# A change to a kernel

A Trainium2 kernel in Tile. Each change is traced through the code before it is run; then its result is given, and at the end why.

## The inputs

From the reference program:

~~~python
D_MODEL = 4096
BATCH = 1
SEQ = 256
DEPTH = 1
N_META = 16
ATTN_HEADS = 16
HEAD_DIM = 128
D_ATTN = ATTN_HEADS * HEAD_DIM
D_CONV = D_MODEL - D_ATTN
CONV_GROUPS = 16
CONV_WIDTH = 3
D_MIX = D_ATTN + D_CONV
D_IN = 4 * D_ATTN + 4 * D_CONV
Q_BLOCK = 128
EPS = 1e-6
kernel_name = "hymba_stickbreak_shortconv_hybrid"
_drawn_inputs = setup_inputs
def setup_inputs(seed: int = 0) -> dict:
    key = jax.random.key(seed)
    ks = jax.random.split(key, 10)
    f32 = jnp.float32
    x = jax.random.normal(ks[0], (BATCH, SEQ, D_MODEL), f32)
    meta_tokens = jax.random.normal(ks[1], (N_META, D_MODEL), f32)
    norm_g = 1.0 + 0.01 * jax.random.normal(ks[2], (DEPTH, D_MODEL), f32)
    w_in = jax.random.normal(ks[3], (DEPTH, D_MODEL, D_IN), f32) * (D_MODEL ** -0.5)
    conv_w = jax.random.normal(ks[4], (DEPTH, CONV_WIDTH, D_CONV), f32) * (CONV_WIDTH ** -0.5)
    attn_norm_g = 1.0 + 0.01 * jax.random.normal(ks[5], (DEPTH, D_ATTN), f32)
    conv_norm_g = 1.0 + 0.01 * jax.random.normal(ks[6], (DEPTH, D_CONV), f32)
    w_out = jax.random.normal(ks[7], (DEPTH, D_MIX, D_MODEL), f32) * (D_MIX ** -0.5)
    final_norm_g = 1.0 + 0.01 * jax.random.normal(ks[8], (D_MODEL,), f32)
    return {"x": x, "meta_tokens": meta_tokens, "norm_g": norm_g, "w_in": w_in,
            "conv_w": conv_w, "attn_norm_g": attn_norm_g, "conv_norm_g": conv_norm_g,
            "w_out": w_out, "final_norm_g": final_norm_g}
def setup_inputs(seed=0):
    import zlib
    import numpy as np
    out = dict(_drawn_inputs(seed))
    spreads = {}
    factors = {'norm_g': 4.176, 'attn_norm_g': 8.0, 'conv_norm_g': 8.0, 'final_norm_g': 5.659}
    for name, (base, spread) in spreads.items():
        noise = np.random.default_rng([zlib.crc32(name.encode()), seed]).standard_normal(out[name].shape)
        drawn = base * np.exp(spread * noise) if base else spread * noise
        out[name] = __import__('jax').numpy.asarray(drawn.astype(out[name].dtype))
    for name, factor in factors.items():
        out[name] = (out[name] * factor).astype(out[name].dtype)
    return out
~~~

## The kernel

This version passes the check below.

~~~python
import math
from contextlib import ExitStack
import concourse.bass as bass
import concourse.tile as tile
from concourse import mybir
from concourse._compat import with_exitstack
F32 = mybir.dt.float32
F32R = mybir.dt.float32r
I32 = mybir.dt.int32
AF = mybir.ActivationFunctionType
ALU = mybir.AluOpType
AX = mybir.AxisListType
P = 128
D = 4096
KC = D // P
SEQ = 256
META = 16
L = SEQ + META
XROW = 320
HEADS = 16
UNITS = 32
UNITS_PER = 16
GROUPS = 8
EPS = 1e-6
ZW = 416
NEG = -1.0e30
SEED = float(0x5F1FFFF9)
NA = 2.38924456
NB = 0.703952253
RS = -0.375 * NB
WARM = 10
LOADS, SPLITS, RING = 8, 5, 6
SJ = (4, 6, 8, 10, 12, 14)
OUT_ORDER = (0, 1, 2, 3, 8, 4, 9, 5, 10, 6, 11, 7, 12, 13, 14, 15)
OUT_SJ = (8, 9, 10, 11, 12, 13)
def seven(g, j):
    return j in (OUT_SJ if g >= GROUPS else SJ if g else ())
G0, CW0, AG0, CG0, NPAR = 0, 32, 80, 96, 112
@with_exitstack
def kernel_body(ctx, tc, xt, xin, xm, par, fg, w1, w2, out):
    nc = tc.nc
    const = ctx.enter_context(tc.tile_pool(name="const", bufs=1))
    wk = ctx.enter_context(tc.tile_pool(name="wk", bufs=1))
    wp = ctx.enter_context(tc.tile_pool(name="wp", bufs=4))
    wp.tile([P, 56], F32, name="pad_w", bufs=1)
    wk.tile([P, 16], F32, name="pad_wk")
    pp = ctx.enter_context(tc.tile_pool(name="pp", bufs=1, space=bass.MemoryType.PSUM))
    dp = ctx.enter_context(tc.tile_pool(name="dp", bufs=1, space=bass.MemoryType.DRAM))
    turn = [0]
    hd = {}
    def bank(nm, i=None):
        if i is None:
            i = turn[0] % 8 if "all" in hd else 4 + turn[0] % 4
            turn[0] += 1
        return pp.tile([P, 512], F32, tag=f"b{i}", name=nm)
    ones = wk.tile([P, P], F32, tag="zl", name="ones")
    nc.vector.memset(ones, 1.0 / P)
    warm = bank("warm")
    for _ in range(WARM):
        nc.tensor.matmul(out=warm[:, :P], lhsT=ones, rhs=ones, start=True, stop=True)
    pt = const.tile([P, NPAR], F32, name="pt")
    nc.sync.dma_start(out=pt, in_=par)
    pieces = []
    ends = {}
    fin = {}
    ms = [("m", g) for g in range(GROUPS - 1)]
    for g in range(GROUPS):
        for j in range(KC // 2):
            pieces += [(q, g, j) for q in ("ABTU" if seven(g, j) else "AB")]
            if g == 0 and 4 <= j < 13:
                pieces.append(("x", j - 4))
        fin[g] = len(pieces) - 1
        for u, b in ((0, 0), (0, 1), (1, 0), (1, 1), (0, 2), (0, 3), (1, 2), (1, 3)):
            for kc in range(4):
                pieces.append(("p", (2 * g + u, b), kc))
            ends.setdefault(g, []).append(len(pieces) - 1)
            if g == GROUPS - 1 and b == 2 + u:
                pieces += ms[2 * u:2 * u + 2]
    n1 = len(pieces)
    for g in range(GROUPS, GROUPS + 3):
        for at_, j in enumerate(OUT_ORDER):
            for q in "ABTU" if seven(g, j) else "AB":
                pieces.append((q, g, j))
                if g == GROUPS and (at_, q) in ((2, "A"), (3, "A"), (9, "A")):
                    pieces.append(ms[{2: 4, 3: 5, 9: 6}[at_]])
        fin[g] = len(pieces) - 1
    for nb in range(6, 9):
        for kc in range(16 if nb < 7 else 8):
            pieces.append(("o", nb, kc))
    n = len(pieces)
    where, c1, c2 = {}, 0, 0
    for i, p in enumerate(pieces):
        if p[0] in "pAB" and i < n1:
            where[i] = w1[c1]
            c1 += 1
        elif p[0] in "ABo":
            where[i] = w2[c2]
            c2 += 1
    mixd = [dp.tile([P, 4, SEQ], F32, name=f"mixd{g}") for g in range(GROUPS - 1)]
    ident = const.tile([P, P], F32, name="ident")
    nc.vector.memset(ident, 0.0)
    nc.gpsimd.affine_select(out=ident, in_=ident, pattern=[[-1, P]], compare_op=ALU.not_equal, fill=1.0,
                            base=0, channel_multiplier=1)
    eight = const.tile([P, META], F32, name="eight")
    nc.vector.memset(eight, 1.0)
    nc.gpsimd.affine_select(out=eight, in_=eight, pattern=[[-8, META]], compare_op=ALU.is_ge, fill=0.0,
                            base=0, channel_multiplier=1)
    nc.gpsimd.affine_select(out=eight, in_=eight, pattern=[[8, META]], compare_op=ALU.is_ge, fill=0.0,
                            base=7, channel_multiplier=-1)
    at = const.tile([P, 4 * P], F32, name="at")
    nc.vector.memset(at[:, :P], 0.0)
    a3 = const.tile([META, P], F32, name="a3")
    nc.vector.memset(a3, 0.0)
    zmask = const.tile([P, L], F32, name="zmask")
    nc.vector.memset(zmask, 0.0)
    nc.gpsimd.affine_select(out=zmask[:, L - P:], in_=zmask[:, L - P:], pattern=[[-1, P]],
                            compare_op=ALU.is_gt, fill=NEG, base=0, channel_multiplier=1)
    one = const.tile([P, 1], F32, name="one")
    nc.vector.memset(one, 1.0)
    half = const.tile([P, 1], F32, name="half")
    nc.vector.memset(half, 0.5)
    rstd = const.tile([P, L], F32, name="rstd")
    rt = const.tile([P, 2], F32, name="rt")
    rq = const.tile([P, 2], F32, name="rq")
    rt2 = const.tile([P, 2], F32, name="rt2")
    fac = const.tile([P, 8], F32, name="fac")
    sq9 = const.tile([P, 9], F32, name="sq9")
    def rsqrt_raw(src, n, eps, x, y, t):
        v = nc.vector
        v.tensor_scalar(out=x, in0=src, scalar1=eps, scalar2=None, op0=ALU.add)
        v.tensor_scalar(out=y.bitcast(I32), in0=x.bitcast(I32), scalar1=-0.5, scalar2=SEED,
                        op0=ALU.mult, op1=ALU.add)
        v.tensor_tensor(out=t, in0=y, in1=y, op=ALU.mult)
        v.tensor_tensor(out=t, in0=t, in1=x, op=ALU.mult)
        v.scalar_tensor_tensor(out=y, in0=t, scalar=-NA, in1=y, op0=ALU.add, op1=ALU.mult)
        v.scalar_tensor_tensor(out=t, in0=y, scalar=NB * NB, in1=y, op0=ALU.mult, op1=ALU.mult)
        v.tensor_tensor(out=t, in0=t, in1=x, op=ALU.mult)
        v.scalar_tensor_tensor(out=t, in0=t, scalar=-10.0 / 3.0, in1=t, op0=ALU.add, op1=ALU.mult)
        v.scalar_tensor_tensor(out=y, in0=t, scalar=5.0, in1=y, op0=ALU.add, op1=ALU.mult)
        return y
    def small(nm):
        return [wk.tile([P, 4], F32, tag=f"sm{i}", name=f"{nm}{i}") for i in range(3)]
    xctx = ExitStack()
    xp = xctx.enter_context(tc.tile_pool(name="xp", bufs=1, side="right"))
    xs = [xp.tile([P, 4, 2, XROW], F32R, name=f"xs{j}") for j in range(8)]
    xp.tile([P, 40], F32, name="pad_x")
    sctx = ExitStack()
    sp = sctx.enter_context(tc.tile_pool(name="sp", bufs=1))
    S = {j: sp.tile([P, 2, 4, P], F32R, name=f"sum{j}") for j in SJ}
    xr = {}
    def load_x(j, parts=1):
        t = wk.tile([P, 2, L], F32, tag="cb" if j % 2 else "cq", name=f"xr{j}")
        for i in range(parts):
            c = slice(2 * i // parts, 2 * (i + 1) // parts)
            nc.sync.dma_start(out=t[:, c, :], in_=xt[:, 2 * j + c.start:2 * j + c.stop, :])
        xr[j] = t
    def prep_x(j, parts=1):
        t = xr.pop(j)
        x = xs[j // 2][:, 2 * (j % 2):2 * (j % 2) + 2, :, :L]
        for i in range(2):
            g = pt[:, G0 + 2 * j + i:G0 + 2 * j + i + 1]
            if i or parts == 2:
                nc.vector.tensor_scalar(out=t[:, i, :], in0=t[:, i, :], scalar1=g, scalar2=None, op0=ALU.mult)
            else:
                nc.scalar.mul(out=t[:, i, :], in_=t[:, i, :], mul=g)
            if parts == 2:
                nc.scalar.copy(out=x[:, i, 0, :], in_=t[:, i, :])
                nc.vector.tensor_tensor(out=x[:, i, 1, :], in0=t[:, i, :], in1=x[:, i, 0, :].bitcast(F32), op=ALU.subtract)
        if parts == 1:
            nc.scalar.copy(out=x[:, :, 0, :], in_=t)
            nc.vector.tensor_tensor(out=x[:, :, 1, :], in0=t, in1=x[:, :, 0, :].bitcast(F32), op=ALU.subtract)
        if j in SJ:
            token_sums(S[j], t[:, :, META:], j)
    def token_sums(dst, t, j):
        a11, a21 = t[:, 0, :P], t[:, 0, P:]
        a12, a22 = t[:, 1, :P], t[:, 1, P:]
        f = wk.tile([P, 4, P], F32, tag="u2", name=f"sf{j}", bufs=2)
        v = nc.gpsimd
        v.tensor_tensor(out=f[:, 0, :], in0=a21, in1=a22, op=ALU.subtract)
        v.tensor_tensor(out=f[:, 2, :], in0=a11, in1=a21, op=ALU.subtract)
        v.tensor_tensor(out=f[:, 1, :], in0=f[:, 0, :], in1=a11, op=ALU.subtract)
        v.tensor_tensor(out=f[:, 3, :], in0=a12, in1=f[:, 1, :], op=ALU.add)
        nc.scalar.copy(out=dst[:, 0], in_=f)
        nc.vector.tensor_tensor(out=dst[:, 1], in0=f, in1=dst[:, 0].bitcast(F32), op=ALU.subtract)
    mixh, mixl = [], []
    def open_mix(g0):
        if g0 == 0:
            sctx.close()
        mixp = ctx.enter_context(tc.tile_pool(name=f"mixp{g0}", bufs=1))
        mixh.extend(mixp.tile([P, 4, SEQ], F32R, name=f"mixh{g}") for g in range(g0, g0 + 4))
        mixl.extend(mixp.tile([P, 4, SEQ], F32R, name=f"mixl{g}") for g in range(g0, g0 + 4))
    raws, splits, S2 = {}, {}, {}
    def load(i):
        p = pieces[i]
        if p[0] in "TU":
            return
        if p[:2] == ("A", 0) and p[2] > 0:
            load_x(p[2])
        t = wp.tile([P, 1024], F32, tag="raw", name=f"raw{i}", bufs=5)
        raws[i] = t
        if p[0] == "x":
            if p[1] < 8:
                r, c = divmod(p[1], 4)
                nc.sync.dma_start(out=t, in_=xin[r * P:(r + 1) * P, c * 1024:(c + 1) * 1024])
            else:
                nc.sync.dma_start(out=t[:, :512], in_=xm)
        elif p[0] == "m":
            nc.sync.dma_start(out=t.rearrange("p (a b) -> p a b", a=4), in_=mixd[p[1]])
        elif i < 2:
            for h in range(2):
                nc.sync.dma_start(out=t[:, 512 * h:512 * h + 512], in_=where[i][:, 512 * h:512 * h + 512])
                if i == 0 and h == 0:
                    nc.sync.dma_start(out=xr[0][:, 1:, :], in_=xt[:, 1:2, :])
        else:
            nc.sync.dma_start(out=t, in_=where[i])
    sums = {}
    def split(i):
        p = pieces[i]
        if p[:2] == ("A", 0):
            prep_x(p[2], 2 if p[2] == 0 else 1)
        parts = 2 if i < 2 else 1
        if p[0] == "x":
            t = raws.pop(i)
            w = 1024 if p[1] < 8 else 512
            nc.scalar.activation(out=t[:, :w], in_=t[:, :w], func=AF.Square, accum_out=sq9[:, p[1]:p[1] + 1])
            return
        if p[0] == "m":
            t = raws.pop(i).rearrange("p (a b) -> p a b", a=4)
            h, lo = mixh[p[1]], mixl[p[1]]
            nc.scalar.copy(out=h, in_=t)
            nc.vector.tensor_tensor(out=lo, in0=t, in1=h.bitcast(F32), op=ALU.subtract)
            for q in range(2):
                j = 2 * p[1] + q
                if j in OUT_SJ:
                    if j < 12:
                        S2[j] = fgs["pool"].tile([P, 2, 4, P], F32R, tag=f"keep{j - 8}", name=f"osum{j}")
                    else:
                        S2[j] = wk.tile([P, 2, 4, P], F32R, tag="cq" if j == 12 else "cb", name=f"osum{j}")
                    token_sums(S2[j], t[:, 2 * q:2 * q + 2], f"o{j}")
            return
        t = sums.pop(p) if p[0] in "TU" else raws.pop(i)
        two = p[0] in "AB" and seven(p[1], p[2])
        w = 512 if two and p[0] == "B" else 1024
        if n - 8 <= i < n - RING:
            h, lo = (fgs["pool"].tile([P, 1024], F32R, tag=f"keep{2 * (i - n + 8) + q}", name=f"keep{i}_{q}")
                     for q in range(2))
        else:
            h = wp.tile([P, 1024], F32R, tag="wh", name=f"wh{i}", bufs=RING)
            lo = wp.tile([P, 1024], F32R, tag="wl", name=f"wl{i}", bufs=RING)
        for q in range(parts):
            c = slice(q * w // parts, (q + 1) * w // parts)
            nc.scalar.copy(out=h[:, c], in_=t[:, c])
            nc.vector.tensor_tensor(out=lo[:, c], in0=t[:, c], in1=h[:, c].bitcast(F32), op=ALU.subtract)
        splits[i] = (h, lo)
        if two and p[0] == "A":
            sums[p] = t
        elif two:
            a = sums.pop(("A",) + p[1:])
            s = wp.tile([P, 1024], F32, tag="tt", name=f"t{i}", bufs=1)
            for q in range(2):
                c = slice(512 * q, 512 * q + 512)
                nc.vector.tensor_tensor(out=s[:, c], in0=a[:, c], in1=t[:, 512:], op=ALU.add)
            nc.vector.tensor_tensor(out=a[:, 512:], in0=a[:, 512:], in1=s[:, :512], op=ALU.add)
            nc.vector.tensor_tensor(out=a[:, :512], in0=t[:, :512], in1=a[:, 512:], op=ALU.add)
            sums[("T",) + p[1:]], sums[("U",) + p[1:]] = s, a
    psum = {}
    def mm_k(ps, b, k, h, lo):
        x = xs[k // 4][:, k % 4, :, :L]
        s = 0 if b < 2 else META - 2
        o = ps[:, s:L]
        nc.tensor.matmul(out=o, lhsT=h, rhs=x[:, 0, s:], start=k == 0, stop=False)
        nc.tensor.matmul(out=o, lhsT=h, rhs=x[:, 1, s:], start=False, stop=False)
        nc.tensor.matmul(out=o, lhsT=lo, rhs=x[:, 0, s:], start=False, stop=k == KC - 1)
    def mm_p(key, j, a, h, lo):
        o = psum[key]
        last = left[key] == 1
        nc.tensor.matmul(out=o, lhsT=a[1], rhs=h, start=key not in begun, stop=False)
        begun.add(key)
        nc.tensor.matmul(out=o, lhsT=a[0], rhs=h, start=False, stop=False)
        nc.tensor.matmul(out=o, lhsT=a[0], rhs=lo, start=False, stop=last)
        left[key] -= 1
    begun, left = set(), {}
    D11, D12, D21, D22, P1, P5, P7, P6 = range(8)
    USES = {"A": (P1, D12), "B": (D11,), "T": (P5, P7), "U": (D21, P6)}
    def works(i):
        _, g, j = pieces[i]
        lo_, hi_ = slice(0, 512), slice(512, 1024)
        def a(t, kk):
            k = 2 * j + kk
            if g >= GROUPS:
                return [m[k // 4][:, k % 4, t * P:(t + 1) * P] for m in (mixh, mixl)]
            return [xs[k // 4][:, k % 4, q, META + t * P:META + (t + 1) * P] for q in range(2)]
        if not seven(g, j):
            return {"A": ((D11, a(0, 0), lo_), (D21, a(1, 0), lo_), (D12, a(0, 1), hi_), (D22, a(1, 1), hi_)),
                    "B": ((D11, a(0, 1), lo_), (D21, a(1, 1), lo_), (D12, a(0, 0), hi_), (D22, a(1, 0), hi_))}
        def s(q):
            t = (S2 if g >= GROUPS else S)[j]
            return [t[:, 0, q - 1], t[:, 1, q - 1]]
        return {"A": ((P1, a(0, 0), lo_), (D12, s(4), hi_)), "B": ((D11, a(0, 1), lo_),),
                "T": ((P5, s(1), lo_), (P7, s(3), hi_)), "U": ((D21, a(1, 1), lo_), (P6, s(2), hi_))}
    for q, g, j in (p for p in pieces if p[0] in "ABTU"):
        for o in USES[q] if seven(g, j) else (D11, D21, D12, D22):
            left[g, o] = left.get((g, o), 0) + 1
    def mm_in(i):
        p = pieces[i]
        if p[0] in "xm":
            return
        wh, wl = splits.pop(i)
        if p[0] == "p":
            _, (u, b), kc = p
            if kc == 0:
                psum[u, b, "p"] = bank(f"mm{u}_{b}")
            for kk in range(8):
                c = slice(kk * P, (kk + 1) * P)
                mm_k(psum[u, b, "p"], b, kc * 8 + kk, wh[:, c], wl[:, c])
            return
        for q, st, c in works(i)[p[0]]:
            key = p[1], q
            if key not in begun:
                psum[key] = bank(f"P{q}_{p[1]}", (q + 4) % 8 if p[1] == GROUPS + 1 else q)
            mm_p(key, p[2], st, wh[:, c], wl[:, c])
    tasks = []
    def later(at, fn, *args):
        tasks.append((at, fn, args))
    def run_tasks(i):
        ready = [t for t in tasks if t[0] <= i]
        for t in ready:
            tasks.remove(t)
        for t in sorted(ready, key=lambda t: t[0]):
            t[1](*t[2])
    V, A, G, T = nc.vector, nc.scalar, nc.gpsimd, nc.tensor
    def finish_stats():
        sst = wk.tile([P, 4], F32, tag="sm3", name="sst")
        V.tensor_reduce(out=sst[:, 0:1], in_=sq9[:, 0:4], axis=AX.X, op=ALU.add)
        V.tensor_reduce(out=sst[:, 1:2], in_=sq9[:, 4:8], axis=AX.X, op=ALU.add)
        V.tensor_copy(out=sst[:, 2:3], in_=sq9[:, 8:9])
        rep = wk.tile([P, 3, P], F32, tag="u2", name="rep", bufs=2)
        for i in range(3):
            V.tensor_scalar(out=rep[:, i, :], in0=ones, scalar1=sst[:, i:i + 1], scalar2=None, op0=ALU.mult)
        ss = bank("ss_x")
        T.matmul(out=ss[:, :META], lhsT=rep[:, 2, :], rhs=eight, start=True, stop=True)
        T.matmul(out=ss[:, META:META + P], lhsT=rep[:, 0, :], rhs=ident, start=True, stop=True)
        T.matmul(out=ss[:, META + P:L], lhsT=rep[:, 1, :], rhs=ident, start=True, stop=True)
        m = wk.tile([P, L], F32, tag="zm", name="xmean")
        V.tensor_scalar(out=m, in0=ss[:, :L], scalar1=1.0 / 32.0, scalar2=None, op0=ALU.mult)
        x, y, t = (wk.tile([P, L], F32, tag=q, name=f"st{q}", bufs=2 if q == "u2" else 1) for q in ("u2", "zl", "kT1"))
        u = rsqrt_raw(m, L, EPS, x, y, t)
        V.tensor_scalar(out=rstd, in0=u, scalar1=RS, scalar2=None, op0=ALU.mult)
        V.tensor_scalar(out=sst[:, :2], in0=sst[:, :2], scalar1=1.0 / D, scalar2=None, op0=ALU.mult)
        u = rsqrt_raw(sst[:, :2], 2, EPS, *(q[:, :2] for q in small("rt")))
        V.tensor_scalar(out=rt, in0=u, scalar1=RS, scalar2=None, op0=ALU.mult)
        V.tensor_scalar(out=rq, in0=rt, scalar1=1.0 / math.sqrt(P), scalar2=None, op0=ALU.mult)
        V.tensor_tensor(out=rt2, in0=rt, in1=rt, op=ALU.mult)
        for q in range(4):
            V.tensor_scalar(out=fac[:, 2 * q:2 * q + 2], in0=rt if q < 2 else rt2, scalar1=RS, scalar2=None,
                            op0=ALU.mult)
    def blocks(dst, src, n):
        d = dst.rearrange("p (c x) -> p c x", c=n)
        s = src.rearrange("p (c x) -> p c x", c=n)
        for i in range(4):
            for j in range(4):
                o = d[32 * j:32 * j + 32, :, 32 * i:32 * i + 32]
                x = s[32 * i:32 * i + 32, :, 32 * j:32 * j + 32]
                if (i + j) % 2:
                    V.tensor_copy(out=o, in_=x)
                else:
                    A.copy(out=o, in_=x)
    cy = {}
    def k_block(u, src):
        kt = wk.tile([P, L], F32, tag=f"kT{u % 2}", name=f"kT{u}")
        V.tensor_tensor(out=kt, in0=src, in1=rstd, op=ALU.mult)
        hd[u, "k"] = kt
    def v_block(u, src, at_):
        vt = wk.tile([P, L + META], F32, tag="vt", name=f"vt{u}")
        G.memset(vt[:, L:L + META], 0.0)
        V.tensor_tensor(out=vt[:, :L], in0=src, in1=rstd, op=ALU.mult)
        def vtrans():
            y = wk.tile([P, 416], F32, tag="zs", name=f"yv{u}")
            V.transpose(out=y[:, :L + META], in_=vt[:, :L + META])
            vv = wk.tile([P, 2 * P], F32, tag=f"vv{u % 2}", name=f"vv{u}")
            blocks(vv, y[:, :2 * P], 2)
            v3 = wk.tile([META, P], F32, tag=f"v3{u % 2}", name=f"v3{u}")
            for i in range(4):
                A.copy(out=v3[:, 32 * i:32 * i + 32], in_=y[32 * i:32 * i + META, 2 * P:2 * P + 32])
            hd[u, "v"] = (vv, v3)
        later(at_, vtrans)
    def c_block(u, src):
        c = wk.tile([P, SEQ + 2], F32, tag="cc", name=f"cc{u}")
        V.tensor_tensor(out=c, in0=src, in1=rstd[:, META - 2:], op=ALU.mult)
        hd[u, "c"] = c
    def h_block(u, src, at_):
        c = hd.pop((u, "c"))
        V.tensor_tensor(out=c, in0=src, in1=c, op=ALU.mult)
        def conv():
            V.tensor_tensor(out=c, in0=c, in1=rstd[:, META - 2:], op=ALU.mult)
            y = wk.tile([P, SEQ], F32, tag=f"cy{u % 2}", name=f"cy{u}")
            w = [pt[:, CW0 + 3 * u + i:CW0 + 3 * u + i + 1] for i in range(3)]
            V.tensor_scalar(out=y, in0=c[:, 0:SEQ], scalar1=w[0], scalar2=None, op0=ALU.mult)
            V.scalar_tensor_tensor(out=y, in0=c[:, 1:SEQ + 1], scalar=w[1], in1=y, op0=ALU.mult, op1=ALU.add)
            V.scalar_tensor_tensor(out=y, in0=c[:, 2:SEQ + 2], scalar=w[2], in1=y, op0=ALU.mult, op1=ALU.add)
            cy[u] = y
        later(at_, conv)
    def plain_block(u, b, e):
        ps = psum.pop((u, b, "p"))
        if b == 0:
            k_block(u, ps[:, :L])
        elif b == 1:
            v_block(u, ps[:, :L], e + 4 if u % 2 == 0 else e + 2)
        elif b == 2:
            c_block(u, ps[:, META - 2:L])
        else:
            h_block(u, ps[:, META - 2:L], e + 1)
    gr = {}
    def evict_sums(g):
        cq = wk.tile([P, 2, 512], F32, tag="cq", name=f"cq{g}")
        cb = wk.tile([P, 2, 512], F32, tag="cb", name=f"cb{g}")
        gr[g] = dict(cq=cq, cb=cb)
        if g == 0:
            return
        p1, p5, p7, p6 = (psum.pop((g, q)) for q in (P1, P5, P7, P6))
        A.copy(out=cq[:, 0], in_=p1)
        V.tensor_tensor(out=cb[:, 0], in0=p6, in1=cq[:, 0], op=ALU.add)
        V.tensor_tensor(out=cq[:, 1], in0=p7, in1=cb[:, 0], op=ALU.add)
        V.tensor_tensor(out=cb[:, 0], in0=p5, in1=cb[:, 0], op=ALU.subtract)
        V.tensor_tensor(out=cb[:, 1], in0=p5, in1=cq[:, 1], op=ALU.subtract)
    def evict(g):
        s = gr[g]
        for q, d in ((D11, s["cq"][:, 0]), (D21, s["cq"][:, 1]), (D12, s["cb"][:, 0]), (D22, s["cb"][:, 1])):
            if g:
                V.tensor_tensor(out=d, in0=psum.pop((g, q)), in1=d, op=ALU.add)
            else:
                A.copy(out=d, in_=psum.pop((g, q)))
        for c, q in (("cq", "h"), ("cb", "c")):
            v = s[c].rearrange("p t (u w x) -> p t u w x", u=2, w=2)
            s[q] = v[:, :, :, 0, :], v[:, :, :, 1, :]
    def silu(g, q):
        z = gr[g][q][1]
        s = wk.tile([P, 2, 2, P], F32, tag="u2", name=f"sg{q}{g}", bufs=2)
        for t in range(2):
            A.activation(out=s[:, t], in_=z[:, t], func=AF.Sigmoid, scale=rt[:, t:t + 1])
            G.tensor_tensor(out=z[:, t], in0=z[:, t], in1=s[:, t], op=ALU.mult)
    def conv_out(g):
        bb, z = gr[g]["c"]
        for t in range(2):
            G.tensor_tensor(out=z[:, t], in0=z[:, t], in1=bb[:, t], op=ALU.mult)
            for u in range(2):
                y = cy[2 * g + u].rearrange("p (t x) -> p t x", t=2)
                G.tensor_tensor(out=z[:, t, u], in0=z[:, t, u], in1=y[:, t], op=ALU.mult)
    def norm(g, q):
        y = gr[g][q][1]
        f = 0 if q == "h" else 4
        ss = wk.tile([P, 4], F32, tag="sm3", name=f"ss{q}{g}")
        j = wk.tile([P, P], F32, tag="junk", name=f"j{q}{g}")
        for t in range(2):
            for u in range(2):
                A.activation(out=j, in_=y[:, t, u], func=AF.Square, scale=(rt if q == "h" else rt2)[:, t:t + 1],
                             accum_out=ss[:, 2 * u + t:2 * u + t + 1])
        V.tensor_scalar(out=ss, in0=ss, scalar1=1.0 / P, scalar2=None, op0=ALU.mult)
        r = rsqrt_raw(ss, 4, EPS, *small(f"n{q}{g}_"))
        V.tensor_tensor(out=ss, in0=r, in1=fac[:, f:f + 4], op=ALU.mult)
        for t in range(2):
            for u in range(2):
                A.mul(out=y[:, t, u], in_=y[:, t, u], mul=ss[:, 2 * u + t:2 * u + t + 1])
    def mix_t(g, q, u, o):
        y = gr[g][q][1]
        for t in range(2):
            T.transpose(out=o[:, t * P:(t + 1) * P], in_=y[:, t, u], identity=ident)
    def mix_out(g, q, us, o):
        m0 = 0 if q == "h" else 2
        gc = AG0 if q == "h" else CG0
        for i, u in enumerate(us):
            p = o[:, i * SEQ:(i + 1) * SEQ]
            gn = pt[:, gc + 2 * g + u:gc + 2 * g + u + 1]
            if g < GROUPS - 1:
                m = wk.tile([P, SEQ], F32, tag="u2", name=f"mf{q}{g}_{u}", bufs=2)
                A.mul(out=m, in_=p, mul=gn)
                A.dma_start(out=mixd[g][:, m0 + u, :], in_=m)
            else:
                h, lo = mixh[g][:, m0 + u, :], mixl[g][:, m0 + u, :]
                A.mul(out=h, in_=p, mul=gn)
                V.scalar_tensor_tensor(out=lo, in0=p, scalar=gn, in1=h.bitcast(F32), op0=ALU.mult, op1=ALU.subtract)
    def q_t(g):
        q = gr[g]["h"][0]
        o = bank(f"qT{g}")
        for u in range(2):
            for t in range(2):
                c = (2 * u + t) * P
                T.transpose(out=o[:, c:c + P], in_=q[:, t, u], identity=ident)
        A.copy(out=q, in_=o.rearrange("p (u t x) -> p t u x", u=2, t=2))
    def scores(g, u):
        q = gr[g]["h"][0]
        kt = hd[2 * g + u, "k"]
        z = bank(f"z{g}_{u}")
        T.matmul(out=z[:, :144], lhsT=q[:, 0, u], rhs=kt[:, :144], start=True, stop=True)
        T.matmul(out=z[:, 144:ZW], lhsT=q[:, 1, u], rhs=kt, start=True, stop=True)
        zm = wk.tile([P, 448], F32, tag="zm", name=f"zm{g}_{u}")[:, :ZW]
        V.scalar_tensor_tensor(out=zm[:, :144], in0=z[:, :144], scalar=rq[:, 0:1], in1=zmask[:, P:],
                               op0=ALU.mult, op1=ALU.add)
        V.scalar_tensor_tensor(out=zm[:, 144:], in0=z[:, 144:ZW], scalar=rq[:, 1:2], in1=zmask,
                               op0=ALU.mult, op1=ALU.add)
        l = wk.tile([P, 448], F32, tag="zl", name=f"zl{g}_{u}")[:, :ZW]
        A.activation(out=l, in_=zm, func=AF.Abs)
        A.activation(out=l, in_=l, func=AF.Tanh, scale=0.5)
        A.activation(out=l, in_=l, func=AF.Ln, scale=0.5, bias=half)
        gr[g]["z", u] = zm, l
    def weights(g, u):
        zm, l = gr[g].pop(("z", u))
        s = wk.tile([P, 416], F32, tag="zs", name=f"zs{g}_{u}")
        V.scalar_tensor_tensor(out=s, in0=zm, scalar=0.0, in1=l, op0=ALU.max, op1=ALU.subtract)
        for c, n in ((0, 144), (144, L)):
            V.tensor_tensor_scan(out=l[:, c:c + n][:, ::-1], data0=one.broadcast_to([P, n]),
                                 data1=s[:, c:c + n][:, ::-1], initial=0.0, op0=ALU.mult, op1=ALU.add)
        V.tensor_tensor(out=s, in0=zm, in1=l, op=ALU.subtract)
        za = wk.tile([P, 448], F32, tag="zm", name=f"za{g}_{u}")
        G.memset(za[:, 3 * P:], 0.0)
        a = za[:, P:3 * P].rearrange("p (a b) -> p a b", a=2)
        A.activation(out=a, in_=s[:, :288].rearrange("p (a b) -> p a b", a=2)[:, :, :P], func=AF.Exp)
        A.activation(out=za[:, :P], in_=s[:, 272:400], func=AF.Exp)
        A.activation(out=za[:, 3 * P:3 * P + META], in_=s[:, P:P + META], func=AF.Exp)
        A.activation(out=za[:, 3 * P + 32:3 * P + 32 + META], in_=s[:, 400:], func=AF.Exp)
        gr[g]["za", u] = za
    def trans(g, u):
        za = gr[g].pop(("za", u))
        y = wk.tile([P, 448], F32, tag="zl", name=f"ya{g}_{u}")
        V.transpose(out=y, in_=za)
        blocks(at[:, P:], y[:, :3 * P], 3)
        V.tensor_copy(out=at[:META, P - META:P], in_=y[96:96 + META, 400:416])
        V.tensor_copy(out=a3[:, P - META:], in_=y[96:96 + META, 432:448])
    def po_mm(g, u, o):
        vv, v3 = hd[2 * g + u, "v"]
        T.matmul(out=o[:, :P], lhsT=at[:, 2 * P:3 * P], rhs=vv[:, :P], start=True, stop=False)
        T.matmul(out=o[:, :P], lhsT=at[:, :P], rhs=vv[:, P:], start=False, stop=True)
        T.matmul(out=o[:, P:SEQ], lhsT=at[:, 3 * P:], rhs=vv[:, :P], start=True, stop=False)
        T.matmul(out=o[:, P:SEQ], lhsT=at[:, P:2 * P], rhs=vv[:, P:], start=False, stop=False)
        T.matmul(out=o[:, P:SEQ], lhsT=a3, rhs=v3, start=False, stop=True)
    def po_out(g, u, o):
        gt = gr[g]["h"][1][:, :, u]
        V.tensor_tensor(out=gt, in0=o[:, :SEQ].rearrange("p (t x) -> p t x", t=2), in1=gt, op=ALU.mult)
    def conv_t(us):
        o = bank(f"ct{us[0]}")
        for n, u in enumerate(us):
            for t in range(2):
                T.transpose(out=o[:, n * SEQ + t * P:n * SEQ + (t + 1) * P], in_=cy[u][:, t * P:(t + 1) * P], identity=ident)
        for n, u in enumerate(us):
            A.copy(out=cy[u], in_=o[:, n * SEQ:(n + 1) * SEQ])
    def po(g, u):
        o = bank(f"po{g}_{u}")
        po_mm(g, u, o)
        po_out(g, u, o)
    def mix(g, q):
        o = bank(f"mx{q}{g}")
        for u in range(2):
            mix_t(g, q, u, o[:, u * SEQ:(u + 1) * SEQ])
        mix_out(g, q, (0, 1), o)
    def plan_group(g):
        f = fin[g]
        later(f + 1, silu, g, "h")
        later(f + 1, silu, g, "c")
        later(f + 2, q_t, g)
        for u, z in ((0, f + 6), (1, f + 15)):
            later(z, scores, g, u)
            later(z + 3, weights, g, u)
            later(z + 5, trans, g, u)
            later(z + 8, po, g, u)
        later(f + 25, norm, g, "h")
        later(f + 29 if g < GROUPS - 1 else n1 + 1, mix, g, "h")
        e = ends[g][7]
        later(e + 2, conv_t, (2 * g, 2 * g + 1))
        later(e + 3, conv_out, g)
        later(e + 5, norm, g, "c")
        later(e + 8, mix, g, "c")
    res, fgs, acc, sqs = [], {}, [], []
    def open_tail():
        hd["w_out"] = True
        xctx.close()
        open_mix(4)
        tp = ctx.enter_context(tc.tile_pool(name="tp", bufs=1, side="right"))
        res.extend(tp.tile([P, D], F32, name=f"res{t}") for t in range(2))
        acc.extend(tp.tile([P, 1], F32, name=f"acc{t}") for t in range(2))
        sqs.extend(tp.tile([P, 1], F32, name=f"sq{t}") for t in range(2))
        fgs["pool"] = tp
        for q in range(4):
            tp.tile([P, 1024], F32R, tag=f"keep{q}", name=f"none{q}")
        tp.tile([P, 24], F32, name="pad_k")
    def cols(nb):
        return (nb * 512, 512) if nb < 7 else (3584 + (nb - 7) * 256, 256)
    def load_res(nb):
        c, w = cols(nb)
        for t in range(2):
            nc.sync.dma_start(out=res[t][:, c:c + w], in_=xin[t * P:(t + 1) * P, c:c + w])
        f = fgs["pool"].tile([P, 512], F32, tag="fg", name=f"fg{nb}", bufs=2)
        nc.sync.dma_start(out=f[:, :w], in_=fg[:, c:c + w].broadcast_to([P, w]))
        fgs[nb] = f
    def out_sums(g):
        p1, p5, p7, p6 = (psum.pop((g, q)) for q in (P1, P5, P7, P6))
        c = 1024 * (g - GROUPS)
        (r11, r12), (r21, r22) = ([res[t][:, c + 512 * q:c + 512 * q + 512] for q in range(2)] for t in range(2))
        s = wk.tile([P, 512], F32, tag="u2", name=f"os{g}", bufs=2)
        A.copy(out=s, in_=p1)
        V.tensor_tensor(out=r11, in0=p1, in1=r11, op=ALU.add)
        V.tensor_tensor(out=s, in0=p6, in1=s, op=ALU.add)
        V.tensor_tensor(out=r12, in0=p5, in1=r12, op=ALU.add)
        V.tensor_tensor(out=r22, in0=p5, in1=r22, op=ALU.add)
        V.tensor_tensor(out=r12, in0=r12, in1=s, op=ALU.subtract)
        V.tensor_tensor(out=s, in0=p7, in1=s, op=ALU.add)
        V.tensor_tensor(out=r21, in0=r21, in1=s, op=ALU.add)
        V.tensor_tensor(out=r22, in0=r22, in1=s, op=ALU.subtract)
    def mm_out(i, ts):
        _, nb, kc = pieces[i]
        wh, wl = splits[i]
        _, w = cols(nb)
        nm = 1024 // w
        if kc == 0:
            for t in ts:
                psum["o", nb, t] = bank(f"mo{nb}_{t}")
        for t in ts:
            for kk in range(nm):
                m = nm * kc + kk
                h = wh[:, kk * w:(kk + 1) * w]
                lo = wl[:, kk * w:(kk + 1) * w]
                o = psum["o", nb, t][:, :w]
                mh = mixh[m // 4][:, m % 4, t * P:(t + 1) * P]
                ml = mixl[m // 4][:, m % 4, t * P:(t + 1) * P]
                T.matmul(out=o, lhsT=ml, rhs=h, start=m == 0, stop=False)
                T.matmul(out=o, lhsT=mh, rhs=h, start=False, stop=False)
                T.matmul(out=o, lhsT=mh, rhs=lo, start=False, stop=m == UNITS - 1)
    def out_block(nb, t):
        c, w = cols(nb)
        r = res[t][:, c:c + w]
        y = wk.tile([P, 512], F32, tag="u2", name=f"y{nb}_{t}", bufs=2)[:, :w]
        V.tensor_tensor(out=y, in0=psum.pop(("o", nb, t))[:, :w], in1=r, op=ALU.add)
        j = bank(f"junk{nb}_{t}")[:, :w] if nb == 8 else y
        if nb < 8:
            V.tensor_tensor(out=r, in0=y, in1=fgs[nb][:, :w], op=ALU.mult)
        A.activation(out=j, in_=y, func=AF.Square, accum_out=sqs[t] if nb else acc[t])
        if nb == 8:
            V.tensor_tensor(out=r, in0=y, in1=fgs[nb][:, :w], op=ALU.mult)
        if 0 < nb < 8:
            V.tensor_tensor(out=acc[t], in0=acc[t], in1=sqs[t], op=ALU.add)
        if nb == 7:
            V.tensor_scalar(out=acc[t], in0=acc[t], scalar1=1.0 / D, scalar2=EPS, op0=ALU.mult, op1=ALU.add)
    def finish(t):
        x, xb, y, ys, u = (const.tile([P, 1], F32, name=f"fin{t}_{i}") for i in range(5))
        v = nc.vector
        v.scalar_tensor_tensor(out=x, in0=sqs[t], scalar=1.0 / D, in1=acc[t], op0=ALU.mult, op1=ALU.add)
        v.tensor_scalar(out=y.bitcast(I32), in0=x.bitcast(I32), scalar1=-0.5, scalar2=SEED,
                        op0=ALU.mult, op1=ALU.add)
        v.tensor_scalar(out=xb, in0=x, scalar1=NB * NB, scalar2=None, op0=ALU.mult)
        v.tensor_scalar(out=u, in0=y, scalar1=y, scalar2=x, op0=ALU.mult, op1=ALU.mult)
        v.tensor_scalar(out=y, in0=u, scalar1=-NA, scalar2=y, op0=ALU.add, op1=ALU.mult)
        v.tensor_scalar(out=u, in0=y, scalar1=y, scalar2=xb, op0=ALU.mult, op1=ALU.mult)
        v.tensor_scalar(out=ys, in0=y, scalar1=RS, scalar2=None, op0=ALU.mult)
        v.tensor_scalar(out=u, in0=u, scalar1=-10.0 / 3.0, scalar2=u, op0=ALU.add, op1=ALU.mult)
        v.tensor_scalar(out=u, in0=u, scalar1=5.0, scalar2=ys, op0=ALU.add, op1=ALU.mult)
        c = 0
        for w, eng in ((256, v), (512, nc.scalar), (1024, v), (1024, nc.scalar), (1280, v)):
            r = res[t][:, c:c + w]
            if eng is v:
                v.tensor_scalar(out=r, in0=r, scalar1=u, scalar2=None, op0=ALU.mult)
            else:
                nc.scalar.mul(out=r, in_=r, mul=u)
            nc.sync.dma_start(out=out[t * P:(t + 1) * P, c:c + w], in_=r)
            c += w
    load_x0 = wk.tile([P, 2, L], F32, tag="cq", name="xr0")
    nc.sync.dma_start(out=load_x0[:, :1, :], in_=xt[:, :1, :])
    xr[0] = load_x0
    loaded, halved = 0, 0
    for g in range(GROUPS):
        plan_group(g)
    tasks.sort(key=lambda t: t[0])
    later(fin[0], finish_stats)
    for i in range(1 - SPLITS, n):
        ahead = min(4, max(0, i - (n - 16) + 5))
        while loaded < min(i + LOADS + ahead + 1, n):
            load(loaded)
            loaded += 1
        while halved < min(i + SPLITS + ahead + 1, n):
            split(halved)
            halved += 1
        if i < 0:
            continue
        p = pieces[i]
        if i < n1:
            mm_in(i)
            if p[0] == "p" and p[2] == 3:
                plain_block(*p[1], i)
            if p[0] == ("U" if p[1] else "B") and p[2] == SJ[-1]:
                evict_sums(p[1])
                if p[1] == GROUPS - 1:
                    open_mix(0)
            if i in fin.values():
                evict(pieces[i][1])
            if i == n1 - 1:
                open_tail()
        elif p[0] in "ABTU":
            mm_in(i)
            g = p[1]
            if p[0] == "B" and p[2] in (2, 3):
                load_res(2 * (g - GROUPS) + p[2] - 2)
            if p[0] == "U" and p[2] == OUT_SJ[-1]:
                out_sums(g)
            if i == fin[g]:
                for q, nb, t in ((D11, 0, 0), (D12, 1, 0), (D21, 0, 1), (D22, 1, 1)):
                    psum["o", 2 * (g - GROUPS) + nb, t] = psum.pop((g, q))
                for nb in range(2):
                    for t in range(2):
                        out_block(2 * (g - GROUPS) + nb, t)
        elif p[0] == "o":
            if "all" not in hd:
                hd["all"], turn[0] = True, 4
            _, nb, kc = p
            final = nb == 8
            mm_out(i, (0,) if final else (0, 1))
            if kc == 3:
                load_res(nb)
            if kc == (15 if nb < 7 else 7):
                for t in (0,) if final else (0, 1):
                    out_block(nb, t)
        run_tasks(i)
    assert not tasks
    finish(0)
    for i in range(n - 8, n):
        mm_out(i, (1,))
    out_block(8, 1)
    finish(1)
def _w1(w_in, np):
    w = w_in.reshape(KC, P, 8, HEADS, P).transpose(2, 3, 1, 0, 4)
    q, k, v, g, b, c, h, z = w
    kinds = (k, v, c, h)
    out = []
    for gr in range(GROUPS):
        us = 2 * gr, 2 * gr + 1
        n1 = [t[u] for u in us for t in (q, g)]
        n2 = [t[u] for u in us for t in (b, z)]
        for j in range(KC // 2):
            k1, k2 = 2 * j, 2 * j + 1
            out.append(np.concatenate([t[:, k1] for t in n1] + [t[:, k2] for t in n2], axis=1))
            out.append(np.concatenate([t[:, k2] for t in n1] + [t[:, k1] for t in n2], axis=1))
        for u, kind in ((0, 0), (0, 1), (1, 0), (1, 1), (0, 2), (0, 3), (1, 2), (1, 3)):
            for kc in range(4):
                out.append(kinds[kind][us[u]][:, 8 * kc:8 * kc + 8].reshape(P, 1024))
    return np.ascontiguousarray(np.stack(out))
def kernel(**inputs):
    import numpy as np
    import concourse.bacc as bacc
    from concourse.bass_utils import run_bass_kernel_spmd
    x = np.ascontiguousarray(np.asarray(inputs["x"])[0])
    meta = np.asarray(inputs["meta_tokens"])
    w_in = np.asarray(inputs["w_in"])[0]
    w_out = np.asarray(inputs["w_out"])[0]
    xt = np.concatenate([meta, x], axis=0).T.reshape(KC, P, L).transpose(1, 0, 2)
    w1 = _w1(w_in, np)
    w = w_out.reshape(2, GROUPS, 2, P, D).transpose(1, 0, 2, 3, 4).reshape(UNITS, P, D)
    out = []
    for c in range(0, 3072, 1024):
        for j in OUT_ORDER:
            m1, m2 = w[2 * j], w[2 * j + 1]
            out.append(np.concatenate([m1[:, c:c + 512], m2[:, c + 512:c + 1024]], axis=1))
            out.append(np.concatenate([m2[:, c:c + 512], m1[:, c + 512:c + 1024]], axis=1))
    wide = w[:, :, 3072:3584].reshape(16, 2, P, 512).transpose(0, 2, 1, 3).reshape(16, P, 1024)
    thin = w[:, :, 3584:].reshape(8, 4, P, 2, 256).transpose(3, 0, 2, 1, 4).reshape(16, P, 1024)
    w2 = np.concatenate([np.stack(out), wide, thin], axis=0)
    par = np.concatenate([
        np.asarray(inputs["norm_g"])[0].reshape(KC, P).T,
        np.asarray(inputs["conv_w"])[0].reshape(3, HEADS, P).transpose(2, 1, 0).reshape(P, 48),
        np.asarray(inputs["attn_norm_g"])[0].reshape(HEADS, P).T,
        np.asarray(inputs["conv_norm_g"])[0].reshape(HEADS, P).T,
    ], axis=1)
    arrays = {
        "xt": np.ascontiguousarray(xt),
        "xin": x,
        "xm": np.ascontiguousarray(meta.reshape(P, 512)),
        "par": np.ascontiguousarray(par),
        "fg": np.ascontiguousarray(np.asarray(inputs["final_norm_g"]).reshape(1, D)),
        "w1": w1,
        "w2": w2,
    }
    nc = bacc.Bacc("TRN2", target_bir_lowering=False, num_devices=1, dynamic_dma_scratch_size=256)
    args = [nc.dram_tensor(n, a.shape, mybir.dt.from_np(a.dtype), kind="ExternalInput").ap()
            for n, a in arrays.items()]
    o = nc.dram_tensor("out", (SEQ, D), F32, kind="ExternalOutput").ap()
    with tile.TileContext(nc) as tc:
        kernel_body(tc, *args, o)
    r = run_bass_kernel_spmd(nc, [arrays], core_ids=[0])
    return r.results[0]["out"].reshape(1, SEQ, D)
~~~

## The check

Each version is built for the chip and then run in the instruction-level simulator with its race detector on. The run must end, and the outputs must be finite and agree with the reference within bounds. A version can fail by a data race, a semaphore race, a deadlock, NaN or inf, wrong values, a read of memory that it has not written, or a refusal by the build. The simulator fills memory that was never written with NaN and refuses most reads of bytes that still belong to an earlier tile. Tile gives a tile its slot at its first write; tiles of one tag take their slots in the order in which the code first writes them, while other ready work may be reordered; a deadlock over slots is found when the kernel is built.

## Change 1, to the kernel above

~~~diff
--- before.py
+++ after.py
@@ -257,9 +257,9 @@
         elif two:
             a = sums.pop(("A",) + p[1:])
             s = wp.tile([P, 1024], F32, tag="tt", name=f"t{i}", bufs=1)
-            for q in range(2):
-                c = slice(512 * q, 512 * q + 512)
-                nc.vector.tensor_tensor(out=s[:, c], in0=a[:, c], in1=t[:, 512:], op=ALU.add)
+            nc.vector.tensor_tensor(out=s.rearrange("p (a b) -> p a b", a=2),
+                                    in0=a.rearrange("p (a b) -> p a b", a=2),
+                                    in1=t[:, 512:].unsqueeze(1).broadcast_to([P, 2, 512]), op=ALU.add)
             nc.vector.tensor_tensor(out=a[:, 512:], in0=a[:, 512:], in1=s[:, :512], op=ALU.add)
             nc.vector.tensor_tensor(out=a[:, :512], in0=t[:, :512], in1=a[:, 512:], op=ALU.add)
             sums[("T",) + p[1:]], sums[("U",) + p[1:]] = s, a
@@ -568,7 +568,7 @@
         later(e + 2, conv_t, (2 * g, 2 * g + 1))
         later(e + 3, conv_out, g)
         later(e + 5, norm, g, "c")
-        later(e + 8, mix, g, "c")
+        later(e + 8 if g < GROUPS - 1 else n1 + 14, mix, g, "c")
     res, fgs, acc, sqs = [], {}, [], []
     def open_tail():
         hd["w_out"] = True
~~~

### Trace

1. The diff, in order.
- Hunk 1, in `split`: two 512-wide adds into `s` (tag `tt`) become one VectorE add over a `[P, 2, 512]` view. Its operands are `s`, `a` and a broadcast of `t[:, 512:]`.
- Hunk 2, in `plan_group`: for g = 7, `mix(7, "c")` moves from `e + 8` to `n1 + 14`. It touches a PSUM bank chosen by `turn`, `cb7` (tag `cb`), and columns 2 and 3 of `mixh[7]` and `mixl[7]`.

2. Hunk 1: does the merged add compute the same bytes? View row 0 is `s[:, :512] = a[:, :512] + t[:, 512:]`, and row 1 is `s[:, 512:] = a[:, 512:] + t[:, 512:]`. These are the old trips q = 0 and q = 1. The output is a separate tile from both inputs, and `a` is altered only by the next two lines. All operands are fp32 in SBUF with 128 partitions, and only the free dimension repeats, on a read. Nothing changes in value.

3. Where was the old time of the mix? In group 7, `ms[2:4]` follow the last "p" piece, so `e = ends[7][7]` = n1-3. The old time was n1+5, and `norm(7, "c")` runs at n1+2. The new time n1+14 keeps the mix after its norm.

4. Does any read of the mix result now precede it in the code? Positions for g = 8:
- j=0 at n1+0..1 and j=1 at 2..3.
- j=2 at 4 and 6, with an "m" at 5; j=3 at 7 and 9, with an "m" at 8.
- j=8 at 10..13, j=4 at 14..15, j=9 at 16..19, j=5 at 20..21, j=10 at 22..25.
- j=6 at 26 and 28, with `("m", 6)` at 27.
- j=11 at 29..32, j=7 at 33..34, j=12 at 35..38, j=13 at 39..42, j=14 at 43..44, j=15 at 45..46.

Columns 2 and 3 of `mixh[7]` are k = 30 and 31, read by j=15 at n1+45. The write stays ahead of that read.

5. Which bank does the mix take? `bank` without an index gives `4 + turn[0] % 4` while "all" is absent. Calls before it:
- warm 1, ss_x 1, "p" blocks 64;
- q_t 8, scores 16, conv_t 8, po 16, mix h 8;
- mix c of groups 0..6, 7.

The sum is 129, and 129 % 4 = 1, so the tag is `b5`. Indexed banks do not advance `turn`.

6. Is `b5` free at n1+14? For g = 8, `bank(f"P{q}_{p[1]}", ... else q)` gives P5 (value 5) the tag `b5`. Its first write is the T piece of j=8, at n1+12. `pp` has `bufs=1`, so the mix tile waits for P5's release. The last accessors of P5 are the adds in `out_sums(8)`, run at n1+42 after U of j=13. At the old n1+5, P5 had not been written yet.

7. Could the scheduler hold the mix back until `out_sums`, since j=15 comes after it? That needs P5 to finish without the mix. P5 accumulates `"T": ((P5, s(1), lo_), ...)` for j = 8..13, and `s` reads `S2[j]`. For j = 13, `S2[13]` is `wk.tile(..., tag="q"...)` by a quick reading.

8. Correction to step 7: the line is `tag="cq" if j == 12 else "cb"`, so `S2[13]` is in `cb`, with one slot in `wk`. It is written in `split` of `("m", 6)`, piece n1+27. That split runs at iteration n1+22, since `halved < i + SPLITS + ahead + 1` with ahead 0. In code order this follows the mix at n1+14.

9. Who holds `cb` before it? `cb7`, through `gr[7]["c"]`. `mix_t` reads it with `T.transpose(out=o[...], in_=y[:, t, u], ...)`, so `cb7` is released only after those transposes. The chain is:
- the mix transposes wait for `b5`, held by P5 of group 8;
- P5 is released after `out_sums(8)`, which needs T of j=13;
- T of j=13 needs `S2[13]`, which needs the slot of `cb`;
- `cb` is released after the mix transposes.

This is a closed cycle. Reordering ready work does not open it, since each link is a data dependency or a slot release, and tiles of one tag take their slots in the order in which the code first writes them, so the mix cannot take `b5` ahead of P5.

10. Is `cq` also caught? `cq7` is last read by `mix(7, "h")` at n1+1, before P1 opens at n1+10, so `S2[12]` gets its slot.

11. Weighing: hunk 1 is equivalent. Hunk 2 makes a wait cycle over `b5` and `cb`, certain on every schedule and met when slots are assigned at build. No value is computed before that. The forecast is a deadlock.

Verdict before the run: it deadlocks (chance of passing: 4 in 100).

### Result

The version deadlocked.

~~~text
DeadlockException: Deadlock detected!
Tile fg2_16322 (needed by I-16323, InstDMACopy from kernel.py::592) is waiting for a slot of tag 'fg' of pool 'tp' (bufs=2); all of that tag's slots are held by fg0_15613, fg1_15659.
Tile mxc7_15728 (needed by I-15729, InstMatmult from kernel.py::467) is waiting for a slot of tag 'b5' of pool 'pp' (bufs=1); all of that tag's slots are held by P5_8_15689.
Tile osum13_15848 (needed by I-15854, InstTensorCopy from kernel.py::183) is waiting for a slot of tag 'cb' of pool 'wk' (bufs=1); all of that tag's slots are held by cb7_14141.
Tile wh655_16086 (needed by I-16088, InstTensorCopy from kernel.py::252) is waiting for a slot of tag 'wh' of pool 'wp' (bufs=6); all of that tag's slots are held by wh648_15998, wh650_16032, wh651_16041, wh652_16053, wh653_16065, wh654_16077.
Tile raw660_16118 (needed by I-16119, InstDMACopy from kernel.py::215) is waiting for a slot of tag 'raw' of pool 'wp' (bufs=5); all of that tag's slots are held by raw655_16051, raw656_16063, raw657_16075, raw658_16084, raw659_16096.
If the tiles on a line above must be live at the same time, raise bufs= for their tag or give some of them another tag.
  line 782, in kernel: with tile.TileContext(nc) as tc:
~~~

## Trying a fix

Step 9 found this fault. The message matches it: `mxc7_15728` waits for `b5`, held by `P5_8_15689`, while `osum13_15848` waits for `cb`, held by `cb7_14141`. The `n1 + 14` in `plan_group` sets it off; the repair must place the mix ahead of P5's first write.

~~~diff
--- before.py
+++ after.py
@@ -569,5 +569,5 @@
         later(e + 3, conv_out, g)
         later(e + 5, norm, g, "c")
-        later(e + 8 if g < GROUPS - 1 else n1 + 14, mix, g, "c")
+        later(e + 8 if g < GROUPS - 1 else n1 + 11, mix, g, "c")
     res, fgs, acc, sqs = [], {}, [], []
     def open_tail():
~~~

At n1+11 the mix still runs six pieces later than the old n1+5, but takes `b5` before T of j=8 at n1+12 first writes P5. Its transposes then need only `cb7`, and P5 waits for `mix_out`, which needs nothing of group 8. `cb` is free before `S2[13]`. The `fg`, `wh` and `raw` waits should follow away. The count of 129 bank calls is unchanged. The remaining risk is the merged add, which has not run yet. Chance of passing: 93 in 100.

The patched version passed the check.

The run confirms that with the mix at n1+11 the version builds and passes, merged add included; that add was not tested alone, and the patched version was not run on a chip. The patch cures the fault and gives up three pieces of the delay. "the repair must place the mix ahead" is too strong: another tag for `S2[13]` could open the cycle, untried. "need only `cb7`" omits `ident` and the earlier `b5` tile's release.

## Why change 1 failed

The case turns on the check's slot rule: tiles of one tag get their slots in the code order of their first writes, and with `bufs=1` the later tile waits for the release of the earlier. A moved task may therefore not fall behind a tile of the tag that it takes when the release of that tile needs the task's result or a slot that the task still holds. Before the change, `e + 8` was n1+5, so the mix took its bank before P5 and had drained it before P5 opened.

On a chip. The build stops while the instructions are being ordered, so no program exists and nothing reaches a chip.

The trace in hindsight. The forecast was right, by the true cause. Steps 5, 6, 8 and 9 decide it, and they hold.

Recounted: e = n1-3, norm at n1+2, T of j = 8 at n1+12, U of j = 13 at n1+42, split of `("m", 6)` at n1+22, and 129 % 4 = 1 all hold.

Step 7 misquotes the tag of `S2[13]`, as step 8 corrects. Step 10 agrees with the message, which lists no `cq` wait. The merged add of step 2 stays in the patched version, which passed the check with it.

To carry over. When a task that takes a rotating PSUM bank is moved later, compute its tag and check whether another tile on that tag, such as an accumulator, is now first written before it, and whether the release of that tile needs the moved task's result or a slot that the moved task still holds.
